# A change to a kernel

A Trainium2 kernel in Tile. Each change is traced through the code before it is run; then its result is given, and at the end why.

## The inputs

From the reference program:

~~~python
D_MODEL = 1024
BATCH = 1
SEQ = 512
DEPTH = 1
HEAD_DIM = 64
RMS_EPS = 1e-6
NEG_INF = -1e30
ATTN_SCALE = HEAD_DIM ** -0.5
POOL_WIDTH = 512
POOL_GROUPS = 4
POOL_GROUP_DIM = POOL_WIDTH // POOL_GROUPS
POOL_WINDOWS = (2, 4, 8, 16)
SWA_Q_HEADS = 8
SWA_KV_HEADS = 2
SWA_GROUP = SWA_Q_HEADS // SWA_KV_HEADS
SWA_WINDOW = 128
SWA_BLOCK = 128
SWA_WIDTH = SWA_Q_HEADS * HEAD_DIM
SWA_KV_WIDTH = SWA_KV_HEADS * HEAD_DIM
MOBA_HEADS = 8
MOBA_BLOCK = 256
MOBA_TOPK = 3
MOBA_Q_CHUNK = 64
MOBA_WIDTH = MOBA_HEADS * HEAD_DIM
N_BRANCH = 3
IN_SIZES = (POOL_WIDTH, POOL_WIDTH,
            SWA_WIDTH, SWA_KV_WIDTH, SWA_KV_WIDTH, SWA_WIDTH,
            MOBA_WIDTH, MOBA_WIDTH, MOBA_WIDTH, MOBA_WIDTH,
            N_BRANCH * D_MODEL)
IN_WIDTH = sum(IN_SIZES)
kernel_name = "hybrid_pool_swa_moba_gated_merge"
_drawn_inputs = setup_inputs
def setup_inputs(seed: int = 0) -> dict:
    key = jax.random.key(seed)
    ks = jax.random.split(key, 11)
    nrm = jax.random.normal
    x = nrm(ks[0], (BATCH, SEQ, D_MODEL), jnp.float32)
    norm_g = 1.0 + 0.05 * nrm(ks[1], (DEPTH, D_MODEL), jnp.float32)
    w_in = nrm(ks[2], (DEPTH, D_MODEL, IN_WIDTH), jnp.float32) * D_MODEL ** -0.5
    pool_w = nrm(ks[3], (DEPTH, POOL_GROUPS, POOL_GROUP_DIM, POOL_GROUP_DIM), jnp.float32) * POOL_GROUP_DIM ** -0.5
    pool_scale = 1.0 + 0.1 * nrm(ks[4], (DEPTH, POOL_WIDTH), jnp.float32)
    sink_logits = 0.5 * nrm(ks[5], (DEPTH, SWA_Q_HEADS), jnp.float32)
    w_proj_a = nrm(ks[6], (DEPTH, POOL_WIDTH, D_MODEL), jnp.float32) * POOL_WIDTH ** -0.5
    w_proj_b = nrm(ks[7], (DEPTH, SWA_WIDTH, D_MODEL), jnp.float32) * SWA_WIDTH ** -0.5
    w_proj_c = nrm(ks[8], (DEPTH, MOBA_WIDTH, D_MODEL), jnp.float32) * MOBA_WIDTH ** -0.5
    w_out = nrm(ks[9], (DEPTH, D_MODEL, D_MODEL), jnp.float32) * D_MODEL ** -0.5
    final_norm_g = 1.0 + 0.05 * nrm(ks[10], (D_MODEL,), jnp.float32)
    return {"x": x, "norm_g": norm_g, "w_in": w_in, "pool_w": pool_w, "pool_scale": pool_scale,
            "sink_logits": sink_logits, "w_proj_a": w_proj_a, "w_proj_b": w_proj_b,
            "w_proj_c": w_proj_c, "w_out": w_out, "final_norm_g": final_norm_g}
def setup_inputs(seed=0):
    import zlib
    import numpy as np
    out = dict(_drawn_inputs(seed))
    spreads = {}
    factors = {'sink_logits': 26.121}
    for name, (base, spread) in spreads.items():
        noise = np.random.default_rng([zlib.crc32(name.encode()), seed]).standard_normal(out[name].shape)
        drawn = base * np.exp(spread * noise) if base else spread * noise
        out[name] = __import__('jax').numpy.asarray(drawn.astype(out[name].dtype))
    for name, factor in factors.items():
        out[name] = (out[name] * factor).astype(out[name].dtype)
    return out
~~~

## The kernel

This version passes the check below.

~~~python
from contextlib import ExitStack
import concourse.bass as bass
import concourse.tile as tile
from concourse import mybir
from concourse._compat import with_exitstack
from concourse.masks import make_identity
F32 = mybir.dt.float32
F32R = mybir.dt.float32r
I32 = mybir.dt.int32
AF = mybir.ActivationFunctionType
OP = mybir.AluOpType
P = 128
D = 1024
S = 512
KT = D // P
NT = S // P
HD = 64
NEG = -1e30
BIG = 3e38
EPS = 1e-6
SCALE = HD ** -0.5
WINDOWS = (2, 4, 8, 16)
WIDTHS = (("ax", 512), ("az", 512), ("bq", 512), ("bk", 128), ("bv", 128), ("bz", 512),
          ("cq", 512), ("ck", 512), ("cv", 512), ("cz", 512), ("ga", D), ("gb", D), ("gc", D))
UNITS = ([("cq", i) for i in range(4)] + [("ck", 0), ("ck", 1)] + [("cv", i) for i in range(4)]
         + [("ck", 2), ("ck", 3), ("bk", 0), ("bv", 0)]
         + [(n, i) for n in ("bq", "ax", "az", "bz", "cz") for i in range(4)])
EARLY = 10
START, STEP = 57, 12
SCORE, NORM = (0, 1, 6, 6), 10
TURN_C, TURN_B = (15, 17, 21), (18, 21)
WEIGH = (27, 29)
VTURN, MIX = 12, 22
TAIL = 3
def weight_blocks():
    blocks = [(u, 1024) for u in UNITS]
    late = []
    for j in range(KT):
        blocks.append((("ga", j), 1024))
        if late:
            blocks.append((("wo", late.pop()), 1024))
        blocks += [(("gb", j), 1024), (("gc", j), 1024), (("pab", j), 1024), (("pc", j), 512)]
        if j < KT - TAIL:
            late.append(j)
    blocks += [(("wo", j), 1024) for j in range(KT - TAIL, KT)]
    return blocks
@with_exitstack
def trunk(ctx: ExitStack, tc: tile.TileContext, a, out: bass.AP):
    nc = tc.nc
    pool = ctx.enter_context(tc.tile_pool(name="sb", bufs=1))
    psum = ctx.enter_context(tc.tile_pool(name="ps", bufs=2, space=bass.MemoryType.PSUM))
    def const(name, shape, dt=F32):
        return pool.tile(shape, dt, name=name, tag=name, bufs=1)
    def t2(dt, name):
        return pool.tile([P, S], dt, name=name, tag="t2", bufs=35)
    def bank(tag, name):
        return psum.tile([P, 512], F32, name=name, tag=tag, bufs=2)
    blocks = weight_blocks()
    index = {name: n for n, (name, _) in enumerate(blocks)}
    raw_w, w_hi, w_lo = {}, {}, {}
    done = {"load": 0, "split": 0}
    def raw_tile(n):
        raw_w[n] = pool.tile([P, 1024], F32, name=f"wr{n}", tag="wr", bufs=4)
        return raw_w[n]
    def load_upto(n):
        while done["load"] <= min(n, len(blocks) - 1):
            m = done["load"]
            cols = blocks[m][1]
            nc.sync.dma_start(raw_tile(m)[:, :cols], a["w"][m][:, :cols])
            done["load"] += 1
    def parts_of(n):
        w_hi[n] = pool.tile([P, 1024], F32R, name=f"wh{n}", tag="wh", bufs=3)
        w_lo[n] = pool.tile([P, 1024], F32R, name=f"wl{n}", tag="wl", bufs=3)
    def split_cols(n, c):
        nc.scalar.copy(w_hi[n][:, c], raw_w[n][:, c])
        (nc.gpsimd if 4 <= n < 8 else nc.vector).tensor_sub(w_lo[n][:, c], raw_w[n][:, c], w_hi[n][:, c].bitcast(F32))
    def split_upto(n):
        while done["split"] <= min(n, len(blocks) - 1):
            m = done["split"]
            parts_of(m)
            split_cols(m, slice(0, blocks[m][1]))
            done["split"] += 1
            load_upto(m + 4)
    def weights(name, ahead=2):
        n = index[name]
        split_upto(n + ahead)
        return w_hi[n], w_lo[n]
    def split(src, name):
        hi, lo = t2(F32R, name + "h"), t2(F32R, name + "l")
        nc.scalar.copy(hi, src)
        nc.vector.tensor_sub(lo, src, hi.bitcast(F32))
        return hi, lo
    def mm3(ps, lh, ll, rh, rl, start, stop):
        nc.tensor.matmul(ps, lh, rh, start=start, stop=False)
        nc.tensor.matmul(ps, lh, rl, start=False, stop=False)
        nc.tensor.matmul(ps, ll, rh, start=False, stop=stop)
    opening = ctx.enter_context(ExitStack())
    opening.enter_context(tc.manual_schedule())
    one = const("one", [P, 1])
    nc.vector.memset(one, 1.0)
    nc.scalar.sqrt(one, one)
    zero = const("zero", [P, P])
    nc.vector.memset(zero, 0.0)
    warm = bank("T", "ps_warm")
    for n in range(2):
        nc.tensor.matmul(warm, zero, zero[:, 0:1].to_broadcast([P, 512]), start=True, stop=True)
    g_sb = const("g_sb", [P, KT])
    nc.scalar.dma_start(g_sb, a["norm_g"])
    xT = [t2(F32, f"xT{k}") for k in range(KT)]
    for n in range(2):
        raw_tile(n)
    for k in range(KT):
        nc.sync.dma_start(xT[k], a["xT"][:, k, :])
        if k % 2 == 0:
            c = slice(k * P, (k + 2) * P)
            for n in range(2):
                nc.sync.dma_start(raw_w[n][:, c], a["w"][n][:, c])
    done["load"] = 2
    load_upto(3)
    xn = pool.tile([P, NT, D], F32, name="xn", tag="v", bufs=1, padded_shape=[P, 5, 1024])
    for t in range(NT):
        nc.sync.dma_start(xn[:, t, :], a["x"][t * P:(t + 1) * P, :])
    sink_sb = const("sink_sb", [P, 8])
    nc.gpsimd.dma_start(sink_sb, bass.AP(tensor=a["sink"].tensor, offset=a["sink"].offset, ap=[[0, P], [1, 8]]))
    psc_sb = const("psc_sb", [P, 4])
    nc.gpsimd.dma_start(psc_sb, a["pool_scale"])
    ident = const("ident", [P, P])
    make_identity(nc, ident)
    mask_c = const("mask_c", [P, 512])
    nc.gpsimd.memset(mask_c, 0.0)
    nc.gpsimd.affine_select(out=mask_c[:, 384:], in_=mask_c[:, 384:], compare_op=OP.is_ge, fill=NEG,
                            base=0, pattern=[[-1, P]], channel_multiplier=1)
    mask_s = const("mask_s", [P, 256])
    nc.gpsimd.memset(mask_s, 0.0)
    nc.gpsimd.affine_select(out=mask_s[:, :P], in_=mask_s[:, :P], compare_op=OP.is_gt, fill=NEG,
                            base=0, pattern=[[1, P]], channel_multiplier=-1)
    nc.gpsimd.affine_select(out=mask_s[:, P:], in_=mask_s[:, P:], compare_op=OP.is_ge, fill=NEG,
                            base=0, pattern=[[-1, P]], channel_multiplier=1)
    count = const("count", [P, 16], I32)
    nc.gpsimd.iota(count, pattern=[[1, 16]], base=1, channel_multiplier=0)
    inv_count = const("inv_count", [P, 16])
    nsink = const("nsink", [P, 8])
    xg = []
    for n in range(2):
        parts_of(n)
    first = [bank("big", f"acc{n}") for n in range(2)]
    for k in range(KT):
        hi, lo = t2(F32R, f"xgh{k}"), t2(F32R, f"xgl{k}")
        nc.scalar.activation(hi, xT[k], AF.Copy, scale=g_sb[:, k:k + 1])
        nc.vector.scalar_tensor_tensor(lo, xT[k], g_sb[:, k:k + 1], hi.bitcast(F32),
                                       op0=OP.mult, op1=OP.subtract)
        xg.append((hi, lo))
        if k % 2 == 0:
            for n in range(2):
                split_cols(n, slice(k * P, (k + 2) * P))
        for n in range(2):
            c = slice(k * P, (k + 1) * P)
            mm3(first[n], w_hi[n][:, c], w_lo[n][:, c], hi, lo, k == 0, k == KT - 1)
    nc.vector.tensor_copy(inv_count, count)
    nc.vector.reciprocal(inv_count, inv_count)
    nc.vector.tensor_scalar_mul(nsink, sink_sb, -1.0)
    done["split"] = 2
    small = const("small", [P, 32])
    rstd = const("rstd", [P, NT])
    nscale = const("nscale", [P, NT])
    rstd_bc = const("rstd_bc", [P, S])
    hT = []
    def square(t):
        junk = pool.tile([P, 1280], F32, name=f"junk{t}", tag="p", bufs=2)
        nc.scalar.activation(junk[:, :D], xn[:, t, :], AF.Square, accum_out=small[:, t:t + 1])
    def norm_rows():
        nc.vector.tensor_scalar(small[:, 4:8], small[:, 0:4], 0.25 / D, 0.25 * EPS, op0=OP.mult, op1=OP.add)
        v, y, z = small[:, 4:8], small[:, 8:12], small[:, 12:16]
        nc.scalar.sqrt(y, v)
        nc.vector.reciprocal(z, y)
        nc.vector.tensor_mul(z, z, v)
        nc.vector.tensor_add(z, z, y)
        nc.vector.reciprocal(rstd, z)
        nc.vector.tensor_scalar_mul(nscale, rstd, -SCALE)
    def norm_bcast():
        ps = bank("T", "ps_bc")
        for t in range(NT):
            nc.tensor.transpose(ps[:, t * P:(t + 1) * P], rstd[:, t:t + 1].to_broadcast([P, P]), ident)
        nc.scalar.copy(rstd_bc, ps)
    def normed(k):
        tmp = t2(F32, f"ht{k}")
        nc.vector.scalar_tensor_tensor(tmp, xT[k], g_sb[:, k:k + 1], rstd_bc, op0=OP.mult, op1=OP.mult)
        hi, lo = const(f"hh{k}", [P, S], F32R), const(f"hl{k}", [P, S], F32R)
        nc.scalar.copy(hi, tmp)
        hT.append((hi, lo, tmp))
    def normed_rest(k):
        hi, lo, tmp = hT[k]
        nc.vector.tensor_sub(lo, tmp, hi.bitcast(F32))
        hT[k] = hi, lo
    parts, full = {}, {}
    pw = []
    vt = []
    def evacuate(u, ps):
        kind, i = u
        if kind == "ck" and UNITS.index(u) < EARLY:
            scaled = t2(F32, f"{kind}{i}s")
            nc.vector.tensor_mul(scaled, ps, rstd_bc)
            ps = scaled
        if kind in ("cq", "ck", "bq", "bk"):
            hi, lo = split(ps, f"{kind}{i}")
            two = pool.tile([P, 2, S], F32R, name=f"{kind}{i}two", tag="two", bufs=7)
            top, low = slice(0, HD), slice(HD, P)
            if kind[1] == "q":
                moves = ((top, 0, hi, top), (low, 0, lo, top), (low, 1, hi, low), (top, 1, lo, low))
                parts[u] = two
            else:
                moves = ((top, 0, hi, top), (low, 0, hi, top), (low, 1, hi, low), (top, 1, hi, low))
                parts[u] = two, lo
            for to, side, src, of in moves:
                nc.sync.dma_start(two[to, side, :].bitcast(F32), src[of, :].bitcast(F32))
        elif kind == "cz":
            full[u] = t2(F32, f"{kind}{i}")
            with tc.issue_after(exps[-1].ins):
                if i == 0:
                    for z in [(n, m) for n in ("az", "bz") for m in range(4)]:
                        nc.scalar.activation(full[z], full[z], AF.Silu)
                nc.scalar.activation(full[u], ps, AF.Silu)
        else:
            full[u] = t2(F32, f"{kind}{i}")
            nc.scalar.copy(full[u], ps)
            if kind == "ax":
                pool_windows(i)
    def value_tile():
        if not vt:
            vt.append(pool.tile([P, NT, 10, 2, HD], F32R, name="vt", tag="v", bufs=1))
        return vt[0]
    def keep_v(t, ps):
        p3 = ps.rearrange("p (h d) -> p h d", h=8)
        hi, lo = value_tile()[:, t, :8, 0, :], value_tile()[:, t, :8, 1, :]
        nc.scalar.activation(hi, p3, AF.Copy, scale=rstd[:, t:t + 1])
        nc.vector.scalar_tensor_tensor(lo, p3, rstd[:, t:t + 1], hi.bitcast(F32), op0=OP.mult, op1=OP.subtract)
    def turn_v(u):
        src = full.pop(u)
        ps = bank("T", "ps_v8")
        for t in range(NT):
            nc.tensor.transpose(ps[:, t * P:(t + 1) * P], src[:, t * P:(t + 1) * P], ident)
        p4 = ps.rearrange("p (t h d) -> p t h d", t=NT, h=2)
        for n in range(2):
            hi, lo = value_tile()[:, :, 8 + n, 0, :], value_tile()[:, :, 8 + n, 1, :]
            nc.scalar.copy(hi, p4[:, :, n, :])
            nc.vector.tensor_sub(lo, p4[:, :, n, :], hi.bitcast(F32))
    def pool_windows(i):
        w = WINDOWS[i]
        x = full.pop(("ax", i))
        cur, n = x, 1
        while n < w:
            nxt = t2(F32, f"xs{i}_{n}")
            nc.gpsimd.tensor_copy(nxt[:, :n], cur[:, :n])
            nc.vector.tensor_add(nxt[:, n:], cur[:, n:], cur[:, :S - n])
            cur, n = nxt, 2 * n
        pooled = t2(F32, f"pooled{i}")
        nc.vector.scalar_tensor_tensor(pooled, cur, 1.0 / w, x, op0=OP.mult, op1=OP.subtract)
        e = w - 1
        nc.vector.tensor_mul(pooled[:, :e], cur[:, :e], inv_count[:, :e])
        nc.vector.tensor_sub(pooled[:, :e], pooled[:, :e], x[:, :e])
        parts["pooled", i] = split(pooled, f"po{i}")
    def pool_mix(i):
        if not pw:
            pw_raw = t2(F32, "pw_raw")
            nc.gpsimd.dma_start(pw_raw, a["pool_w"])
            pw.extend(split(pw_raw, "pw"))
        ps = bank("PV", f"ps_mix{i}")
        c = slice(i * P, (i + 1) * P)
        mm3(ps, pw[0][:, c], pw[1][:, c], *parts["pooled", i], True, True)
        full["oa", i] = t2(F32, f"oa{i}")
        nc.scalar.activation(full["oa", i], ps, AF.Copy, scale=psc_sb[:, i:i + 1])
    heads, exps = {}, []
    class Head:
        pass
    def head(s):
        if s not in heads:
            h = heads[s] = Head()
            h.moba = s < 8
            n = s if h.moba else s - 8
            h.block, h.par = divmod(n, 2)
            h.rows = slice(h.par * HD, (h.par + 1) * HD)
            h.sink = h.block + 4 * h.par
            h.v = n if h.moba else 8 + h.par
            h.q = parts["cq" if h.moba else "bq", h.block]
            h.k = parts[("ck", h.block) if h.moba else ("bk", 0)]
            h.p = pool.tile([P, 1280], F32, name=f"p{s}", tag="p", bufs=2)
            h.st = pool.tile([P, 16], F32, name=f"st{s}", tag="st", bufs=4)
            h.pt, h.o = {}, None
        return heads[s]
    def place(h, i):
        if h.moba:
            return 64 * i * (i + 1), (i + 1) * P, 0
        return 256 * i, P if i == 0 else 256, max(0, i - 1) * P
    def score(s, i):
        h = head(s)
        at, n, k0 = place(h, i)
        wide = max(n, 192)
        ps = bank("S", f"ps_s{s}_{i}")
        qc, kc = slice(i * P, (i + 1) * P), slice(k0, k0 + wide)
        nc.tensor.matmul(ps[:, :wide], h.q[:, h.par, qc], h.k[0][:, h.par, kc], start=True, stop=False)
        nc.tensor.matmul(ps[:, :wide], h.q[h.rows, h.par, qc], h.k[1][h.rows, kc], start=False, stop=True)
        dst = h.p[:, at:at + n]
        if h.moba:
            mask, scale, least = mask_c[:, 512 - n:], nscale[:, i:i + 1], BIG
        else:
            mask, scale, least = mask_s[:, 256 - n:], -SCALE, nsink[:, h.sink:h.sink + 1]
        nc.vector.tensor_tensor_reduce(out=dst, in0=ps[:, :n], in1=mask, scale=scale, scalar=least,
                                       op0=OP.add, op1=OP.min, accum_out=h.st[:, i:i + 1])
        exps.append(nc.scalar.activation(dst, dst, AF.Exp, bias=h.st[:, i:i + 1], scale=-1.0,
                                         accum_out=h.st[:, 4 + i:5 + i]))
        if i == NT - 1 and not h.moba:
            exps[-1] = nc.scalar.activation(h.st[:, 8:12], h.st[:, 0:4], AF.Exp, bias=sink_sb[:, h.sink:h.sink + 1])
    def normalise(s):
        h = head(s)
        if not h.moba:
            nc.vector.tensor_add(h.st[:, 4:8], h.st[:, 4:8], h.st[:, 8:12])
        nc.vector.reciprocal(h.st[:, 12:16], h.st[:, 4:8])
        for i in range(NT):
            at, n, _ = place(h, i)
            dst = h.p[:, at:at + n]
            nc.vector.tensor_scalar_mul(dst, dst, h.st[:, 12 + i:13 + i])
    def turn(s, b):
        h = head(s)
        if h.moba:
            cells = ([(0, i) for i in range(4)], [(1, i) for i in range(1, 4)],
                     [(2, 2), (2, 3), None, (3, 3)])[b]
        else:
            cells = ([(0, 0), (0, 1), (2, 2), (2, 3)], [(1, 1), (1, 2), None, (3, 3)])[b]
        ps = bank("T", f"ps_t{s}_{b}")
        x, gap = 0, None
        for cell in cells:
            if cell is None:
                gap = x
                x += 64
                continue
            j, i = cell
            at, n, k0 = place(h, i)
            off = at + j * P - k0
            nc.tensor.transpose(ps[:, x:x + P], h.p[:, off:off + P], ident)
            x += P
        hi, lo = t2(F32R, f"pth{s}_{b}"), t2(F32R, f"ptl{s}_{b}")
        if gap is None:
            spans = [slice(0, x)]
        else:
            spans = [slice(0, gap), slice(gap + 64, x)]
            for t in (hi, lo):
                nc.gpsimd.memset(t[:, gap:gap + 64].bitcast(F32), 0.0)
        for c in spans:
            nc.scalar.copy(hi[:, c], ps[:, c])
            nc.vector.tensor_sub(lo[:, c], ps[:, c], hi[:, c].bitcast(F32))
        h.pt[b] = hi, lo
    def weigh(s, half):
        h = head(s)
        if h.moba:
            steps = [(0, 0, 0, 512, 0), (1, 1, 0, 384, 128), (2, 2, 0, 256, 256), (2, 3, 256, 192, 320)]
        else:
            steps = [(0, 0, 0, 256, 0), (0, 2, 256, 256, 256), (1, 1, 0, 256, 128), (1, 3, 256, 192, 320)]
        if h.o is None:
            h.o = bank("PV", f"ps_o{s}")
        for n in (0, 1) if half == 0 else (2, 3):
            b, j, x, w, q0 = steps[n]
            v = vt[0][:, j, h.v, :, :]
            for e in range(2):
                nc.tensor.matmul(h.o[:, q0:q0 + w], v, h.pt[b][e][:, x:x + w],
                                 start=n == 0 and e == 0, stop=n == 3 and e == 1)
        if half == 1:
            kind = "oc" if h.moba else "ob"
            if h.par == 0:
                full[kind, h.block] = t2(F32, f"{kind}{h.block}")
            rest = t2(F32, f"rest{s}")
            nc.scalar.copy(rest[:HD, :], h.o[HD:, :])
            nc.vector.tensor_add(full[kind, h.block][h.rows, :], h.o[:HD, :], rest[:HD, :])
    todo = {}
    def at(chunk, f, *args):
        todo.setdefault(chunk, []).append((f, args))
    chunk_of = {u: KT * n for n, u in enumerate(UNITS)}
    for n, c in ((2, 15), (3, 16), (4, 22), (5, 28), (6, 34), (7, 40), (8, 49), (9, 57), (10, 65), (11, 73)):
        at(c, split_upto, n)
    for n, c in ((0, 17), (1, 18)):
        at(c, evacuate, UNITS[n], first[n])
    for t, c in enumerate((19, 21, 23, 25)):
        at(c, square, t)
    at(27, norm_rows)
    at(32, norm_bcast)
    for k in range(KT):
        at(32 + 3 + 5 * k, normed, k)
        at(32 + 5 + 5 * k, normed_rest, k)
    for u in UNITS:
        if u[0] == "bv":
            at(chunk_of[u] + VTURN, turn_v, u)
        if u[0] == "ax":
            at(chunk_of[u] + MIX, pool_mix, u[1])
    for s in range(16):
        c = START + STEP * s
        for i, d in enumerate(SCORE):
            at(c + d, score, s, i)
        at(c + NORM, normalise, s)
        for b, d in enumerate(TURN_C if s < 8 else TURN_B):
            at(c + d, turn, s, b)
        for half, d in enumerate(WEIGH):
            at(c + d, weigh, s, half)
    chunk = 15
    def tick():
        nonlocal chunk
        for f, args in todo.pop(chunk, ()):
            f(*args)
        chunk += 1
    tick()
    for n, u in enumerate(UNITS[2:], 2):
        if n == 6:
            opening.close()
        src = xg if n < EARLY else hT
        wh, wl = weights(u, 0 if n < EARLY else 2)
        if u[0] == "cv":
            if u[1] == 0:
                vb = [bank(("big", "PV")[t // 2], f"acc_v{t}") for t in range(NT)]
            for m in range(8):
                k, t = 2 * u[1] + m // 4, m % 4
                tc_, c = slice(t * P, (t + 1) * P), slice(m // 4 * 512, (m // 4 + 1) * 512)
                mm3(vb[t], src[k][0][:, tc_], src[k][1][:, tc_], wh[:, c], wl[:, c], k == 0, k == KT - 1)
                if k == KT - 1:
                    keep_v(t, vb[t])
                tick()
            continue
        ps = bank("big" if n >= 6 else "PV" if n < 4 else "S", f"acc_{u[0]}{u[1]}")
        for k in range(KT):
            c = slice(k * P, (k + 1) * P)
            mm3(ps, wh[:, c], wl[:, c], src[k][0], src[k][1], k == 0, k == KT - 1)
            if k == KT - 1:
                evacuate(u, ps)
            tick()
    assert not todo, sorted(todo)
    acc = pool.tile([P, NT, D], F32, name="acc", tag="v", bufs=1, padded_shape=[P, 5, 1024])
    for t in range(NT):
        nc.gpsimd.dma_start(acc[:, t, :], a["x"][t * P:(t + 1) * P, :])
    fg_sb = [t2(F32, f"fg{n}") for n in range(2)]
    for n in range(2):
        nc.gpsimd.dma_start(fg_sb[n], bass.AP(tensor=a["fg"].tensor, offset=a["fg"].offset + n * 512,
                                              ap=[[0, P], [1, 512]]))
    y = {}
    def gated(n, i):
        o, z = full["o" + n, i], full[n + "z", i]
        nc.vector.tensor_mul(o, o, z)
        y[n, i] = split(o, f"y{n}{i}")
    def gate(n, j, sig, m):
        wh, wl = weights(("g" + n, j))
        ps = bank("big", f"ps_g{n}{j}")
        for k in range(KT):
            c = slice(k * P, (k + 1) * P)
            mm3(ps, wh[:, c], wl[:, c], *hT[k], k == 0, k == KT - 1)
        sig.append(t2(F32, f"sig{n}{j}"))
        last_sig = nc.scalar.activation(sig[m], ps, AF.Sigmoid)
        if (n, j) == ("c", KT - 1):
            with tc.issue_after(last_sig.ins):
                nc.scalar.sqrt(one, one)
    merged = {}
    def project(j, sig):
        m = t2(F32, f"m{j}")
        for b, n in enumerate("abc"):
            if b < 2:
                wh, wl = weights(("pab", j))
                at0 = b * 512
            else:
                wh, wl = weights(("pc", j))
                at0 = 0
            ps = bank("T", f"ps_p{n}{j}")
            for i in range(4):
                c = slice(at0 + i * P, at0 + (i + 1) * P)
                mm3(ps, wh[:, c], wl[:, c], *y[n, i], i == 0, i == 3)
            sg = sig[b]
            if b == 0:
                nc.vector.tensor_mul(m, ps, sg)
            else:
                t = t2(F32, f"t{n}{j}")
                nc.vector.tensor_mul(t, ps, sg)
                nc.vector.tensor_add(m, m, t)
        merged[j] = split(m, f"mg{j}")
    turns = [0]
    def out_bank(name):
        turns[0] += 1
        return bank(("S", "PV")[turns[0] % 2], name)
    def project_out(j):
        wh, wl = weights(("wo", j))
        for t in range(NT):
            for hf in range(2):
                ps = out_bank(f"ps_y{j}_{t}{hf}")
                tc_, c = slice(t * P, (t + 1) * P), slice(hf * 512, (hf + 1) * 512)
                mm3(ps, merged[j][0][:, tc_], merged[j][1][:, tc_], wh[:, c], wl[:, c], True, True)
                nc.vector.tensor_add(acc[:, t, c], acc[:, t, c], ps)
    for j in range(KT):
        sig = []
        gate("a", j, sig, 0)
        if j == 0:
            for i in range(4):
                gated("a", i)
        if 0 < j <= KT - TAIL:
            project_out(j - 1)
        gate("b", j, sig, 1)
        if j == 0:
            for i in range(4):
                gated("b", i)
        gate("c", j, sig, 2)
        if j == 0:
            for i in range(4):
                gated("c", i)
        project(j, sig)
    last = range(KT - TAIL, KT)
    wo = [weights(("wo", j)) for j in last]
    accs = {}
    ss = const("ss", [P, 48])
    prod = {}
    def tail_mm(t, hf, js, lo=0, hi=512):
        tc_, c = slice(t * P, (t + 1) * P), slice(hf * 512 + lo, hf * 512 + hi)
        if (t, hf, lo) not in accs:
            accs[t, hf, lo] = bank({0: "S", 1: "PV", 2: "T", 3: "big"}[t] if lo == 0 else "S", f"ps_z{t}{hf}{lo}")
        for j in js:
            mm3(accs[t, hf, lo][:, :hi - lo], merged[j][0][:, tc_], merged[j][1][:, tc_],
                wo[j - last[0]][0][:, c], wo[j - last[0]][1][:, c], j == last[0], j == last[-1])
    def col(t, n):
        return ss[:, 12 * t + n:12 * t + n + 1]
    def tail_sum(t, hf, part, lo=0, hi=512):
        c = slice(hf * 512 + lo, hf * 512 + hi)
        add = nc.vector.tensor_add(acc[:, t, c], acc[:, t, c], accs[t, hf, lo][:, :hi - lo])
        junk = pool.tile([P, 1280], F32, name=f"sq{t}{part}", tag="p", bufs=2)
        nc.scalar.activation(junk[:, lo:hi], acc[:, t, c], AF.Square, accum_out=col(t, part))
        v = nc.vector.tensor_scalar(col(t, 3 + part), col(t, part), 0.25 / D, 0.25 * EPS if part == 0 else
                                    col(t, 2 + part), op0=OP.mult, op1=OP.add)
        return add, v
    def tail_mul(t, hf, eng, lo=0, hi=512):
        if lo == 0:
            prod[t, hf] = t2(F32, f"yo{t}{hf}")
        eng.tensor_mul(prod[t, hf][:, lo:hi], acc[:, t, hf * 512 + lo:hf * 512 + hi], fg_sb[hf][:, lo:hi])
    def tail_factor(t, part):
        v, y, z, r = col(t, 3 + part), col(t, 6), col(t, 7), col(t, 8)
        nc.scalar.sqrt(y, v)
        nc.vector.reciprocal(z, y)
        nc.vector.scalar_tensor_tensor(z, z, v, y, op0=OP.mult, op1=OP.add)
        nc.vector.reciprocal(r, z)
    def tail_store(t):
        rows = slice(t * P, (t + 1) * P)
        nc.vector.tensor_scalar_mul(prod[t, 1], prod[t, 1], col(t, 8))
        nc.scalar.activation(prod[t, 0], prod[t, 0], AF.Copy, scale=col(t, 8))
        for hf in (1, 0):
            nc.sync.dma_start(out[rows, hf * 512:(hf + 1) * 512], prod[t, hf])
    for t, hf in ((0, 0), (0, 1), (1, 0), (1, 1)):
        tail_mm(t, hf, last[:-1])
    for t, hf in ((0, 0), (0, 1), (1, 0), (1, 1)):
        tail_mm(t, hf, last[-1:])
        tail_sum(t, hf, hf)
        tail_mul(t, hf, nc.vector if t == 1 else nc.gpsimd)
    tail_mm(2, 0, last)
    tail_sum(2, 0, 0)
    tail_mul(2, 0, nc.gpsimd)
    tail_factor(0, 1)
    tail_factor(1, 1)
    tail_store(0)
    tail_mm(2, 1, last)
    tail_sum(2, 1, 1)
    tail_mul(2, 1, nc.gpsimd)
    tail_store(1)
    tail_factor(2, 1)
    tail_mm(3, 0, last)
    tail_sum(3, 0, 0)
    tail_mm(3, 1, last, 0, 256)
    tail_sum(3, 1, 1, 0, 256)
    tail_mm(3, 1, last, 256, 512)
    add, v = tail_sum(3, 1, 2, 256, 512)
    tail_store(2)
    tail_mul(3, 0, nc.gpsimd)
    with tc.issue_after(add.ins):
        tail_mul(3, 1, nc.vector, 0, 256)
    with tc.issue_after(v.ins):
        tail_mul(3, 1, nc.vector, 256, 512)
    tail_factor(3, 2)
    tail_store(3)
def _layout(x, norm_g, w_in, pool_w, pool_scale, sink_logits, w_proj_a, w_proj_b, w_proj_c, w_out,
            final_norm_g):
    import numpy as np
    f = lambda v: np.asarray(v)
    x, w_in, w_out = f(x)[0], f(w_in)[0], f(w_out)[0]
    cols, o = {}, 0
    for n, width in WIDTHS:
        cols[n] = w_in[:, o:o + width]
        o += width
    def pairs(v, axis):
        s = list(v.shape)
        s[axis:axis + 1] = [2, 4, HD]
        return np.swapaxes(v.reshape(s), axis, axis + 1).reshape(v.shape)
    cols["bq"], cols["bz"] = pairs(cols["bq"], 1), pairs(cols["bz"], 1)
    proj = {"a": f(w_proj_a)[0], "b": pairs(f(w_proj_b)[0], 0), "c": f(w_proj_c)[0]}
    def block(w, j):
        k = w.shape[0] // P
        return w[:, j * P:(j + 1) * P].reshape(k, P, P).transpose(1, 0, 2).reshape(P, k * P)
    blocks = weight_blocks()
    w = np.zeros((len(blocks), P, 1024), x.dtype)
    for n, ((kind, j), width) in enumerate(blocks):
        if kind == "pab":
            w[n, :, :512], w[n, :, 512:] = block(proj["a"], j), block(proj["b"], j)
        elif kind == "pc":
            w[n, :, :512] = block(proj["c"], j)
        elif kind == "wo":
            w[n] = w_out[j * P:(j + 1) * P, :]
        elif kind == "cv":
            w[n] = cols[kind][2 * j * P:2 * (j + 1) * P].reshape(2, P, 512).transpose(1, 0, 2).reshape(P, 1024)
        else:
            w[n] = block(cols[kind], j)
    return {
        "x": x,
        "xT": x.T.reshape(KT, P, S).transpose(1, 0, 2),
        "norm_g": f(norm_g)[0].reshape(KT, P).T,
        "w": w,
        "pool_w": f(pool_w)[0].transpose(1, 0, 2).reshape(P, 512),
        "pool_scale": f(pool_scale)[0].reshape(4, P).T,
        "sink": f(sink_logits)[0],
        "fg": f(final_norm_g),
    }
def kernel(**inputs):
    import numpy as _np
    import concourse.bacc as _bacc
    import concourse.tile as _tile
    from concourse import mybir as _mybir
    from concourse.bass_utils import run_bass_kernel_spmd as _run
    nc = _bacc.Bacc("TRN2", target_bir_lowering=False, num_devices=1)
    arrays, args = {}, {}
    for name, v in _layout(**inputs).items():
        v = _np.ascontiguousarray(v)
        arrays[f"in_{name}"] = v
        args[name] = nc.dram_tensor(f"in_{name}", v.shape, _mybir.dt.from_np(v.dtype), kind="ExternalInput").ap()
    out = nc.dram_tensor("out_0", (S, D), _mybir.dt.float32, kind="ExternalOutput").ap()
    with _tile.TileContext(nc) as tc:
        trunk(tc, args, out)
    r = _run(nc, [arrays], core_ids=[0])
    return r.results[0]["out_0"].reshape(1, S, D)
~~~

## The check

Each version is built for the chip and then run in the instruction-level simulator with its race detector on. The run must end, and the outputs must be finite and agree with the reference within bounds. A version can fail by a data race, a semaphore race, a deadlock, NaN or inf, wrong values, a read of memory that it has not written, or a refusal by the build. The simulator fills memory that was never written with NaN and refuses most reads of bytes that still belong to an earlier tile. Tile gives a tile its slot at its first write; tiles of one tag take their slots in the order in which the code first writes them, while other ready work may be reordered; a deadlock over slots is found when the kernel is built. The race detector takes semaphore waits and drains, with what follows from them, as order. Queue order serves between TensorE's matmuls and transposes, except in the row-tile case below; on another engine it does not order a compute instruction's write after an earlier compute instruction's read, whatever the distance. It also counts as data races, when nothing orders them, two engines on one PSUM bank and 32-partition quadrant, reads included; two matmuls from different row tiles of one tiling mode into one bank and quadrant; and two Pool instructions in which different Q7 cores both read or both write the same 16 partitions, the cores being counted from each operand's start partition. A wait on an engine's compute instruction covers its earlier compute instructions. Most reads of SBUF or PSUM bytes last written under another tensor's name are refused, padding included.

## Change 1, to the kernel above

~~~diff
--- before.py
+++ after.py
@@ -52,7 +52,9 @@
     def const(name, shape, dt=F32):
         return pool.tile(shape, dt, name=name, tag=name, bufs=1)
     def t2(dt, name):
-        return pool.tile([P, S], dt, name=name, tag="t2", bufs=35)
+        return pool.tile([P, S], dt, name=name, tag="t2", bufs=31)
+    def pair(dt, name):
+        return pool.tile([P, 2, S], dt, name=name, tag="two", bufs=9)
     def bank(tag, name):
         return psum.tile([P, 512], F32, name=name, tag=tag, bufs=2)
     blocks = weight_blocks()
@@ -85,8 +87,8 @@
         n = index[name]
         split_upto(n + ahead)
         return w_hi[n], w_lo[n]
-    def split(src, name):
-        hi, lo = t2(F32R, name + "h"), t2(F32R, name + "l")
+    def split(src, name, two=None):
+        hi, lo = (t2(F32R, name + "h"), t2(F32R, name + "l")) if two is None else (two[:, 0, :], two[:, 1, :])
         nc.scalar.copy(hi, src)
         nc.vector.tensor_sub(lo, src, hi.bitcast(F32))
         return hi, lo
@@ -203,15 +205,16 @@
             ps = scaled
         if kind in ("cq", "ck", "bq", "bk"):
             hi, lo = split(ps, f"{kind}{i}")
-            two = pool.tile([P, 2, S], F32R, name=f"{kind}{i}two", tag="two", bufs=7)
             top, low = slice(0, HD), slice(HD, P)
             if kind[1] == "q":
-                moves = ((top, 0, hi, top), (low, 0, lo, top), (low, 1, hi, low), (top, 1, lo, low))
-                parts[u] = two
+                two = parts[u] = pair(F32R, f"{kind}{i}two")
+                moves = ((two, top, 0, hi, top), (two, low, 0, lo, top),
+                         (two, low, 1, hi, low), (two, top, 1, lo, low))
             else:
-                moves = ((top, 0, hi, top), (low, 0, hi, top), (low, 1, hi, low), (top, 1, hi, low))
-                parts[u] = two, lo
-            for to, side, src, of in moves:
+                his, los = parts[u] = pair(F32R, f"{kind}{i}his"), pair(F32R, f"{kind}{i}los")
+                moves = [(two, to, side, src, of) for two, src in ((his, hi), (los, lo))
+                         for to, side, of in ((top, 0, top), (low, 0, top), (low, 1, low), (top, 1, low))]
+            for two, to, side, src, of in moves:
                 nc.sync.dma_start(two[to, side, :].bitcast(F32), src[of, :].bitcast(F32))
         elif kind == "cz":
             full[u] = t2(F32, f"{kind}{i}")
@@ -298,7 +301,7 @@
         ps = bank("S", f"ps_s{s}_{i}")
         qc, kc = slice(i * P, (i + 1) * P), slice(k0, k0 + wide)
         nc.tensor.matmul(ps[:, :wide], h.q[:, h.par, qc], h.k[0][:, h.par, kc], start=True, stop=False)
-        nc.tensor.matmul(ps[:, :wide], h.q[h.rows, h.par, qc], h.k[1][h.rows, kc], start=False, stop=True)
+        nc.tensor.matmul(ps[:, :wide], h.q[:, h.par, qc], h.k[1][:, h.par, kc], start=False, stop=True)
         dst = h.p[:, at:at + n]
         if h.moba:
             mask, scale, least = mask_c[:, 512 - n:], nscale[:, i:i + 1], BIG
@@ -433,7 +436,8 @@
     acc = pool.tile([P, NT, D], F32, name="acc", tag="v", bufs=1, padded_shape=[P, 5, 1024])
     for t in range(NT):
         nc.gpsimd.dma_start(acc[:, t, :], a["x"][t * P:(t + 1) * P, :])
-    fg_sb = [t2(F32, f"fg{n}") for n in range(2)]
+    fg_two = pair(F32, "fg")
+    fg_sb = [fg_two[:, n, :] for n in range(2)]
     for n in range(2):
         nc.gpsimd.dma_start(fg_sb[n], bass.AP(tensor=a["fg"].tensor, offset=a["fg"].offset + n * 512,
                                               ap=[[0, P], [1, 512]]))
@@ -442,13 +446,16 @@
         o, z = full["o" + n, i], full[n + "z", i]
         nc.vector.tensor_mul(o, o, z)
         y[n, i] = split(o, f"y{n}{i}")
+    sig_two = {}
     def gate(n, j, sig, m):
         wh, wl = weights(("g" + n, j))
         ps = bank("big", f"ps_g{n}{j}")
         for k in range(KT):
             c = slice(k * P, (k + 1) * P)
             mm3(ps, wh[:, c], wl[:, c], *hT[k], k == 0, k == KT - 1)
-        sig.append(t2(F32, f"sig{n}{j}"))
+        if m == 0:
+            sig_two[j] = pair(F32, f"sig{j}")
+        sig.append(sig_two[j][:, m, :] if m < 2 else t2(F32, f"sig{n}{j}"))
         last_sig = nc.scalar.activation(sig[m], ps, AF.Sigmoid)
         if (n, j) == ("c", KT - 1):
             with tc.issue_after(last_sig.ins):
@@ -474,7 +481,7 @@
                 t = t2(F32, f"t{n}{j}")
                 nc.vector.tensor_mul(t, ps, sg)
                 nc.vector.tensor_add(m, m, t)
-        merged[j] = split(m, f"mg{j}")
+        merged[j] = split(m, f"mg{j}", pair(F32R, f"mg{j}"))
     turns = [0]
     def out_bank(name):
         turns[0] += 1
~~~

### Trace

1. The hunks in order.
 - `t2` goes from 35 to 31 slots of 2 KiB per partition. A new helper `pair` gives [P, 2, S] tiles (4 KiB) under tag "two" with 9 slots, where there were 7.
 - `split` takes an optional pair tile and writes its two halves.
 - `evacuate`: q blocks take one pair. ck and bk blocks take two, `his` and `los`, filled by eight DMAs; `parts[u]` no longer holds the t2 tile `lo`.
 - `score`: the second matmul goes from 64 rows to 128.
 - `fg_sb`: two t2 tiles become halves of one pair.
 - `gate`: the a and b sigmoids share a pair per j; c stays in t2.
 - `merged[j]` moves into a pair.

2. Space. Tag t2 loses 4 × 2048 = 8192 bytes per partition and tag "two" gains 2 × 4096 = 8192. The total is unchanged, so this closes at once.

3. Do 9 "two" slots hold the attention pairs? Unit n runs its chunk k at 8n+k, and `evacuate` runs just before the tick of chunk 8n+7. Head s starts at 57+12s, and its last score is 6 chunks later.
 - cq0 to cq3 take 4. ck0 (before chunk 39) takes 2 and ck1 (47) takes 2, making 8.
 - ck2 (n=10, before 87): heads 0 and 1 ended their scores at 63 and 75, so cq0 and both ck0 tiles are dead. 5 live + 2 = 7.
 - ck3 (before 95): head 3 scores until 99, so block 1 still lives. 7 + 2 = 9.
 - bk0 (before 103): block 1 is dead. 6 + 2 = 8.
 - bq0 (before 119): head 5 scores until 123. 8 + 1 = 9.
 - bq1 (before 127): block 2 is dead. 6 + 1 = 7. bq2 (135) makes 8.
 - bq3 (before 143): head 7 scores until 147, so cq3, two ck3, two bk0 and four bq make 9.
 The maximum is exactly 9. First writes of one tag follow code order, and every slot wait points at accesses earlier in the code, so no cycle can form.

4. Do the late pairs fit? Head 15 starts at 237 and scores until 243, before the loop ends at 271, so all attention pairs are dead. Then come `fg` (1), one `sig` pair per j, and one `mg` pair per j. `project_out(j - 1)` frees merged 0 to 4 while j runs 1 to 5; 5, 6 and 7 live to the tail. At j=7 that is fg + sig7 + mg5, mg6, mg7 = 5 live. There is ample room.

5. Does t2 with 31 slots deadlock at the opening? xT takes 8 and xg 16, making 24. `evacuate` of cq0 and cq1 adds hi and lo, which die after their DMAs: 26. At ck0 (39), xT[0] died at 35 (`at(32 + 3 + 5 * k, normed, k)`), so 7 + 16 + `scaled`, hi, lo = 26. At ck1 (47) three xT tiles are dead: 5 + 16 + 3 = 24. The old `lo` of each k block used to stay; now it dies after its DMAs. Under `manual_schedule` each queue follows code order, so the extra DMAs on sync wait only for earlier instructions. This fits.

6. t2 in the middle. Head 0 first turns at 72, when only xg6 and xg7 remain besides a few others. One moba head holds at most 6 transposed tiles; `weigh` half 0 kills four before the next head's first turn in the same chunk. At chunk 175: oc 4, oa 2, pw 2, po2 2, the windows' x, cur, nxt, pooled plus two split tiles, and at most 6 of a head: about 22.

7. t2 at the end of the loop. At 263: oc 4, ob 4 (the last one first written at 254), oa 4, az 4, bz 4, cz 3 = 23, plus 4 of head 15 (turns at 255 and 258) = 27. At 264 two die, and at 266 `rest` comes: 26. At 271, 24 remain. `gated` frees z after the multiply, adds two, then frees o: a peak of 25. `gate("c")` adds one, `project` adds m and t: 27. In the tail the y tiles are dead, so eight `yo` tiles fit. All are below 31.

8. Is `los` laid out so that the new matmul is right? For par 0, `h.q[:, 0, :]` holds q hi of the top head in rows 0–63 and its q lo in rows 64–127. `los[:, 0, :]` gets lo[top] in both halves, from (top, 0, top) and (low, 0, top). The product is qhi·klo + qlo·klo. For par 1, side 1 of q has hi in the low rows and lo in the top rows, and `los` side 1 has lo[low] in both, by (low, 1, low) and (top, 1, low). With the first matmul giving (qhi + qlo)·khi, the sum is the full product, with one tiny term more than before. A wrong head would need a mismatched side, and none is there.

9. Are all bytes written before the read? Each of `his` and `los` gets four DMAs of [64, 512] covering both partition halves and both sides, under its own name. With k0 = 320 as a hypothetical last start the range would matter, but swa uses k0 ≤ 256 with width 256, ending at 512, and moba uses k0 = 0 with width up to 512. The slices stay inside. Tile makes the matmul wait for the DMAs.

10. Row tiles. The removed form used 64 rows starting at 0 or 64; the new one spans all 128, as its neighbour does. The PSUM page of the Trainium skill names different row tiles in one bank as the hazard between TensorE writes; both score matmuls now use the full row range, so the hazard shrinks.

11. Python and operands. `his, los = parts[u] = pair(...), pair(...)` unpacks the tuple and also stores it; `h.k[0]` and `h.k[1]` are pair tiles. The comprehension's `two` is local. `moves` now carries five fields in both branches, and the loop unpacks five. `split` on a pair gives 2-D views; `hi.bitcast(F32)` on a view is also done in `keep_v`. `merged[j][0][:, tc_]` and `fg_sb[hf][:, lo:hi]` slice a view again, an ordinary AP operation.

12. Shared pairs. Sigmoid a writes `[:, 0, :]` and sigmoid b `[:, 1, :]`; `project` reads each after its write, and Tile tracks these. The pair is first written by gate a, and no read reaches an unwritten half. `fg` halves are each filled by one DMA before `tail_mul`. `split(m, ..., pair(...))` writes both halves before `project_out` or `tail_mm` reads them.

13. Weighing. No fault was found. The riskiest point is the "two" tag, which stands at exactly 9 live tiles at ck3, bq0 and bq3; it closes by `SCORE = (0, 1, 6, 6)`, which ends each block's reads before the next pair needs its slot. The new `los` operand closes by its four moves. The forecast is that the version passes.

Verdict before the run: it passes the check (chance of passing: 93 in 100).

### Result

The version passed the check. It also gave the right result on a Trainium2 chip.

## Why change 1 passed

A near version deadlocked:

~~~text
DeadlockException: Deadlock detected!
Tile m6_4037 (needed by I-4057, InstTensorTensor from kernel.py::475) is waiting for a slot of tag 't2' of pool 'sb' (bufs=31); all of that tag's slots are held by fg0_2672, fg1_2673, mg5h_3934, mg5l_3935, siga6_3969, sigb6_4002, sigc6_4035, ya0h_2710, ya0l_2711, ya1h_2715, ya1l_2716, ya2h_2720, ya2l_2721, ya3h_2725, ya3l_2726, yb0h_2763, yb0l_2764, yb1h_2768, yb1l_2769, yb2h_2773, yb2l_2774, yb3h_2778, yb3l_2779, yc0h_2816, yc0l_2817, yc1h_2821, yc1l_2822, yc2h_2826, yc2l_2827, yc3h_2831, yc3l_2832.
[cut]
~~~

From that version to this one (the hunks that bear on the fault; one other is left out):

~~~diff
--- before.py
+++ after.py
@@ -54,4 +54,6 @@
     def t2(dt, name):
         return pool.tile([P, S], dt, name=name, tag="t2", bufs=31)
+    def pair(dt, name):
+        return pool.tile([P, 2, S], dt, name=name, tag="two", bufs=9)
     def bank(tag, name):
         return psum.tile([P, 512], F32, name=name, tag=tag, bufs=2)
@@ -86,6 +88,6 @@
         split_upto(n + ahead)
         return w_hi[n], w_lo[n]
-    def split(src, name):
-        hi, lo = t2(F32R, name + "h"), t2(F32R, name + "l")
+    def split(src, name, two=None):
+        hi, lo = (t2(F32R, name + "h"), t2(F32R, name + "l")) if two is None else (two[:, 0, :], two[:, 1, :])
         nc.scalar.copy(hi, src)
         nc.vector.tensor_sub(lo, src, hi.bitcast(F32))
@@ -437,5 +437,6 @@
     for t in range(NT):
         nc.gpsimd.dma_start(acc[:, t, :], a["x"][t * P:(t + 1) * P, :])
-    fg_sb = [t2(F32, f"fg{n}") for n in range(2)]
+    fg_two = pair(F32, "fg")
+    fg_sb = [fg_two[:, n, :] for n in range(2)]
     for n in range(2):
         nc.gpsimd.dma_start(fg_sb[n], bass.AP(tensor=a["fg"].tensor, offset=a["fg"].offset + n * 512,
@@ -446,4 +447,5 @@
         nc.vector.tensor_mul(o, o, z)
         y[n, i] = split(o, f"y{n}{i}")
+    sig_two = {}
     def gate(n, j, sig, m):
         wh, wl = weights(("g" + n, j))
@@ -452,5 +454,7 @@
             c = slice(k * P, (k + 1) * P)
             mm3(ps, wh[:, c], wl[:, c], *hT[k], k == 0, k == KT - 1)
-        sig.append(t2(F32, f"sig{n}{j}"))
+        if m == 0:
+            sig_two[j] = pair(F32, f"sig{j}")
+        sig.append(sig_two[j][:, m, :] if m < 2 else t2(F32, f"sig{n}{j}"))
         last_sig = nc.scalar.activation(sig[m], ps, AF.Sigmoid)
         if (n, j) == ("c", KT - 1):
@@ -478,5 +482,5 @@
                 nc.vector.tensor_mul(t, ps, sg)
                 nc.vector.tensor_add(m, m, t)
-        merged[j] = split(m, f"mg{j}")
+        merged[j] = split(m, f"mg{j}", pair(F32R, f"mg{j}"))
     turns = [0]
     def out_bank(name):
~~~

Most fragile is tag `t2`, cut to 31 slots, in the merge loop. `project_out(j - 1)` runs only for `0 < j <= KT - TAIL` (5), so `merged[5]` lives until the tail, and `fg` does too. All 24 `y` tiles stay until the last `project`.

The near version kept fg, mg and the sigmoids in `t2`. Its message lists the 31 holders at j = 6: fg 2, mg5 2, sig 3, y 24. The first write of `m6` is the multiply that reads `siga6`. No holder could be released before it: the sigmoids are read at or after it, y by later work, and mg5 and fg only in the tail. That gave no program.

The lines that differ move these tiles into "two": `fg_two = pair(F32, "fg")`, `sig_two[j][:, m, :] if m < 2`, and `pair(F32R, f"mg{j}")`. `t2` then holds 24 y + sigc + m + t = 27 of 31. "two" holds at most fg, mg5, mg6 and then sig7 or mg7: 4 of 9, the attention pairs being dead.

With 35 slots the original peaked in the merge at 24 + 2 + 4 + 3 = 33, when sigc7 is written at j = 7; by the write of m7 the last reads of the `ya` tiles are past. The rule, each tag's live tiles within its slots, comes from the code and the message.

The trace in hindsight. The forecast was right. Steps 4 and 7 decided it, counting 5 live pairs and 27 `t2` tiles in the merge.

Step 5 is false at ck1: "5 + 16 + 3 = 24". ht2 is still live there, since `normed_rest` for k = 2 runs in chunk 47's tick, after `evacuate`; the count is 25.

Step 6 counts too many at chunk 175. `pool_mix` ran at 166 and 174, so oa is 2 and po2 is still live. Head 8, a swa head, holds 4 transposed tiles, under the step's bound of 6; about 16 are live, not 22. Neither reaches 31.

Step 4 counts one pair too many at j = 7: sig7 is last read before mg7 is first written, so 4 pairs are live, not 5.

Two smaller counts in step 7 are off. When `rest` is written at 266 the last two transposed tiles are dead, so 24 are live, not 26. `gated("c", i)` runs after sigc is written, so its peak is 26, not 25. The 27 stands.

The pass settles the doubt over "two" at exactly 9.

To carry over. When a change takes slots from one tag and gives them to another, recount both tags at every phase, including tiles that a late drain such as `TAIL` keeps live until the end.
